# A change to a kernel

A Trainium2 kernel in raw Bass. Each change is traced through the code before it is run; then its result is given, and at the end why.

## The inputs

From the reference program:

~~~python
D_MODEL = 1024
BATCH = 1
SEQ = 1024
DEPTH = 1
RET_HEADS = 4
RET_HD = 64
GDN_HEADS = 4
GDN_HD = 128
HG_HEADS = 4
HG_HD = 64
RET_W = RET_HEADS * RET_HD
GDN_W = GDN_HEADS * GDN_HD
HG_W = HG_HEADS * HG_HD
MIX_W = RET_W + GDN_W + HG_W
CHUNK = 64
CONV_W = 4
ROPE_BASE = 10000.0
N_GROUPS = 4
EXP_PER_GROUP = 8
N_EXPERTS = N_GROUPS * EXP_PER_GROUP
TOP_K = 2
D_EXPERT = 512
MOE_BLOCK = 256
EPS = 1e-6
_SPLITS = (RET_W,) * 4 + (GDN_W,) * 3 + (GDN_HEADS, GDN_HEADS, GDN_W) + (HG_W,) * 4
IN_W = sum(_SPLITS)
_SPLIT_IDX = tuple(int(v) for v in np.cumsum(_SPLITS)[:-1])
kernel_name = 'hybrid_ret_gdn_hgrn2_hmoe'
_drawn_inputs = setup_inputs
def setup_inputs(seed: int = 0) -> dict:
    key = jax.random.key(seed)
    ks = jax.random.split(key, 20)
    f32 = jnp.float32
    def nrm(k, shape, scale):
        return jax.random.normal(k, shape, f32) * scale
    return {
        'x': nrm(ks[0], (BATCH, SEQ, D_MODEL), 1.0),
        'w_in': nrm(ks[1], (DEPTH, D_MODEL, IN_W), D_MODEL ** -0.5),
        'w_out': nrm(ks[2], (DEPTH, MIX_W, D_MODEL), MIX_W ** -0.5),
        'gdn_conv': nrm(ks[3], (DEPTH, CONV_W, 3 * GDN_W), CONV_W ** -0.5),
        'gdn_a_log': jnp.log(jax.random.uniform(ks[4], (DEPTH, GDN_HEADS), f32, 1.0, 16.0)),
        'gdn_dt_bias': nrm(ks[5], (DEPTH, GDN_HEADS), 0.5) - 2.0,
        'ret_norm': 1.0 + nrm(ks[6], (DEPTH, RET_W), 0.02),
        'gdn_norm': 1.0 + nrm(ks[7], (DEPTH, GDN_HD), 0.02),
        'hgrn_norm': 1.0 + nrm(ks[8], (DEPTH, HG_W), 0.02),
        'hgrn_lower_bounds': nrm(ks[9], (DEPTH, HG_W), 0.5),
        'attn_norm': 1.0 + nrm(ks[10], (DEPTH, D_MODEL), 0.02),
        'ffn_norm': 1.0 + nrm(ks[11], (DEPTH, D_MODEL), 0.02),
        'router_group': nrm(ks[12], (DEPTH, D_MODEL, N_GROUPS), D_MODEL ** -0.5),
        'router_expert': nrm(ks[13], (DEPTH, D_MODEL, N_EXPERTS), D_MODEL ** -0.5),
        'w_gate': nrm(ks[14], (DEPTH, N_EXPERTS, D_MODEL, D_EXPERT), D_MODEL ** -0.5),
        'w_up': nrm(ks[15], (DEPTH, N_EXPERTS, D_MODEL, D_EXPERT), D_MODEL ** -0.5),
        'w_down': nrm(ks[16], (DEPTH, N_EXPERTS, D_EXPERT, D_MODEL), D_EXPERT ** -0.5),
        'final_norm': 1.0 + nrm(ks[17], (D_MODEL,), 0.02),
    }
def setup_inputs(seed=0):
    import zlib
    import numpy as np
    out = dict(_drawn_inputs(seed))
    spreads = {}
    factors = {'ret_norm': 16.064,
     'gdn_norm': 13.272,
     'hgrn_norm': 18.575,
     'final_norm': 8.275,
     'ffn_norm': 4.179}
    for name, (base, spread) in spreads.items():
        noise = np.random.default_rng([zlib.crc32(name.encode()), seed]).standard_normal(out[name].shape)
        drawn = base * np.exp(spread * noise) if base else spread * noise
        out[name] = jnp.asarray(drawn.astype(out[name].dtype))
    for name, factor in factors.items():
        out[name] = (out[name] * factor).astype(out[name].dtype)
    return out
~~~

## The kernel

This version passes the check below. Parts that the changes do not touch are left out, as marked.

~~~python
from contextlib import ExitStack
import numpy as np
import concourse.bass as bass
from concourse import mybir
F32 = mybir.dt.float32
I32 = mybir.dt.int32
ALU = mybir.AluOpType
ACT = mybir.ActivationFunctionType
AX = mybir.AxisListType
P = 128
SEQ = 1024
DM = 1024
NT = SEQ // P
KD = DM // P
# ... lines 15 to 18 left out
GROUPS = ((1024, 384), (1408, 384), (1792, 384), (2176, 384), (3080, 512), (0, 512), (2560, 260), (2820, 260),
          (512, 512), (3592, 512))
NG = len(GROUPS)
# ... lines 22 to 30 stand in the diff
RSQRT_MAGIC = float(0x5F3759DF)
RET_GAMMA = [1.0 - 2.0 ** (-5.0 - h) for h in range(4)]
def const_layout():
    at, off = {}, 0
# ... lines 35 to 42 stand in the diff
EARLY = 128 + 8 + 8 + 8 + 48 + 8 + 2 + 288
def host_consts(given):
    at, n = const_layout()
    c = np.zeros((P, n), np.float32)
    def put(name, a):
        o, w = at[name]
        c[:, o:o + w] = np.asarray(a, np.float32).reshape(P, w)
# ... lines 50 to 71 left out
    lev = np.zeros((P, 8, P))
    for l in range(LEVELS):
        m = 2 ** l
        lev[:, l] = (p // (2 * m) == f // (2 * m)) & (p % (2 * m) < m) & (f % (2 * m) >= m)
    lev[:, 7] = p == f
    put("lev", lev)
# ... lines 78 to 86 stand in the diff
    put("g2", columns(given["ffn_norm"][0]))
    put("gm", np.concatenate([columns(given["ret_norm"][0])] + [columns(given["gdn_norm"][0])] * 4
                             + [columns(given["hgrn_norm"][0])], axis=1))
    put("conv", np.concatenate([columns(given["gdn_conv"][0, j]) for j in range(4)], axis=1))
# ... lines 91 to 100 left out
def bc(ap, n):
    return ap.unsqueeze(ap.ndim).to_broadcast(list(ap.shape) + [n])
def heads(ap, n):
    return ap.unsqueeze(1).to_broadcast([ap.shape[0], n, ap.shape[1]])
def build(nc, a, out, hn_d, h_d, y_d):
    ctx = ExitStack()
    with ctx:
        def sb(name, shape, dt=F32):
            return ctx.enter_context(nc.sbuf_tensor(name, shape, dt))
        sems = {}
        def sem(name):
            if name not in sems:
                sems[name] = ctx.enter_context(nc.semaphore(name))
            return sems[name]
        C_AT, C_N = const_layout()
        cst = sb("cst", [P, C_N])
        def cn(name):
            o, w = C_AT[name]
            return cst[:, o:o + w]
        ident = cn("ident")
        g1c, g2c, gmc, abrow, lbc = cn("g1"), cn("g2"), cn("gm"), cn("ab"), cn("lb")
# ... lines 122 to 131 left out
        used = [0]
        def part(n):
            o = used[0]
            used[0] += n
            assert used[0] <= BIG_N, used[0]
            return big[:, o:o + n]
        def three(ap, x, y):
            return ap.rearrange("p (a b) -> p a b", a=x, b=y)
# ... lines 140 to 156 left out
        S = three(part(512), 4, P)
# ... lines 158 to 170 left out
        mT = three(hE[:, 0:1024], KD, P)
        mix_used = used[0]
# ... lines 173 to 213 stand in the diff
        ssx, mx, rx, tx_ = [sc[:, 160 + NT * k:160 + NT * (k + 1)] for k in range(4)]
        dax, dae, dl, gcol, beta, gc, eG, eGL, ekd, bG, dxx = [sc[:, 8 + 4 * k:12 + 4 * k] for k in range(11)]
# ... lines 216 to 220 left out
        negA, lbv, oml = lbw[:, 0:2, :].rearrange("p a b -> p (a b)"), lbw[:, 2, :], lbw[:, 3, :]
        lbt = sb("lbt", [P, 4, 2])
# ... lines 223 to 229 stand in the diff
               "hn_stored": 32, "UT": LEVELS, "Z": LEVELS - 1, "Zs": LEVELS - 1, "dU": LEVELS - 1,
               "dT": LEVELS - 2, "tconv": 3, "cb_in": 3, "cy": 3, "cexp": 3, "cs": 3, "hKQ": 4, "tm": 2,
# ... lines 232 to 255 left out
        def _(sp):
            sp.dma_start(xin[:, :], x_view[0]).then_inc(sem("x0_loaded"), 16)
            sp.dma_start(cst[:, 0:EARLY], a["consts"][:, 0:EARLY]).then_inc(sem("early_loaded"), 16)
            def load_w(t, n, first=False):
                c0, w = GROUPS[n]
                for half in range(2):
                    if not (first and n < 2):
                        sp.wait_ge(sem("unit_used"), at("unit_used", t, 2 * n + half - 3))
# ... lines 264 to 270 left out
            def load_w_out(k0):
                sp.wait_ge(sem("x_sq"), 2)
# ... lines 273 to 277 left out
            sp.dma_start(cst[:, EARLY:], a["consts"][:, EARLY:]).then_inc(sem("consts_loaded"), 16)
            for n in range(2, NG):
                load_w(0, n)
                for t in ((1,), (2,), (3,), (4,), (5, 6), (7,), (), ())[n - 2]:
                    sp.dma_start(x_all[:, t, :], x_view[t]).then_inc(sem(f"x_all_loaded{t // 6}"), 16)
# ... lines 283 to 289 left out
            sp.wait_ge(sem("unit_used"), 2 * NG * NT)
            first_expert()
            sp.wait_ge(sem("wo"), NT)
            sp.dma_start(wexp[0][2], a["w_down"][0, 0].rearrange("(k p) n -> p k n", p=P)) \
                .then_inc(sem("down_loaded0"), 16)
            def load_matrix(m, par, e):
                name, rows = (("w_gate", "gu_loaded"), ("w_up", "gu_loaded"), ("w_down", "down_loaded"))[m]
                sp.dma_start(wexp[par][m], a[name][0, e].rearrange("(k p) n -> p k n", p=P)) \
# ... lines 298 to 304 stand in the diff
                load_matrix(2, par, e)
            sp.wait_ge(sem("blk_ready"), 1)
            pairs = sp.value_load(blki[0:1, NB_MAX:NB_MAX + 1], min_val=NB_MIN // 2, max_val=NB_MAX // 2)
            second = sp.value_load(blki[0:1, 1:2], min_val=0, max_val=NE - 1)
            sp.wait_ge(sem("idx_seen"), 2)
# ... lines 310 to 314 left out
            sp.wait_ge(sem("slots_ready"), 1)
# ... lines 316 to 324 stand in the diff
            t_ = nc.tensor
            E = Engine(pe, "pe_chain", 0)
            def transposes(bank, blocks, name):
# ... lines 328 to 340 left out
            def project(t, n, nxt, k0, k1):
                c0, w = GROUPS[n]
# ... lines 343 to 364 left out
            def mixer(i, nxt):
# ... lines 366 to 389 left out
                t_.matmul(ps[5][:, 0:4], cn("tri"), gcol, start=True, stop=True).then_inc(sem("Gsum"), 1)
# ... lines 391 to 426 left out
                for l in range(1, LEVELS):
                    E.wait("UT", i, l)
                    each_head(0, A, U, "Z")
                    if l <= 4:
# ... lines 431 to 436 left out
                        for q in range(2):
                            rows = slice(64 * q, 64 * q + 64)
                            for m in range(2):
                                lev = 2 * (l - 1) + m
# ... lines 441 to 515 left out
            pe.wait_ge(sem("picked"), 1)
# ... lines 517 to 561 stand in the diff
                gate_up(2 * q - 1, q - 1, 1)
                x_block(2 * q, q, 0)
                pe.wait_ge(sem("y0_ready"), 2 * q - 1)
                pe.wait_ge(sem("y1_ready"), 2 * q - 1)
# ... lines 566 to 569 left out
                pe.wait_ge(sem("y0_ready"), 2 * q)
                pe.wait_ge(sem("y1_ready"), 2 * q)
# ... lines 572 to 574 left out
            pe.wait_ge(sem("y0_ready"), last_pair * 2 + 1)
            pe.wait_ge(sem("y1_ready"), last_pair * 2 + 1)
            down(last_pair * 2, last_pair, 0)
            h_block(last_pair * 2 + 1)
            pe.wait_ge(sem("y0_ready"), last_pair * 2 + 2)
            pe.wait_ge(sem("y1_ready"), last_pair * 2 + 2)
            down(last_pair * 2 + 1, last_pair, 1)
        @block.scalar
        def _(act):
            s = nc.scalar
            E = Engine(act, "act_chain", ACT_LINKS)
            def copy_group(t, n):
                c0, w = GROUPS[n]
                E.wait("unit_used", t, 2 * n + 2)
                s.activation(pj[:, c0:c0 + w], ps[6 + n % 2][:, 0:w], ACT.Copy).then_inc(sem("proj_copied"), 1)
            def mixer(i, nxt):
# ... lines 591 to 594 left out
                for k in range(3):
                    E.wait("tconv", i, k + 1)
                    s.activation(cb[:, 4 * k:4 * k + 4, 3:131], b4(k), ACT.Copy).then_inc(sem("cb_in"), 1)
# ... lines 598 to 600 left out
                s.activation(hr, ps[3][:, :], ACT.Copy).then_inc(sem("hraw"), 1)
                E.wait("tr", i)
                s.activation(rqT, b4(4), ACT.Copy).then_inc(sem("rqT"), 1)
# ... lines 604 to 608 left out
                s.activation(gt[:, 768:1024], pj[:, C_HG:C_HG + 256], ACT.Tanh, scale=0.5).then_inc(sem("gexp"), 1)
# ... lines 610 to 612 left out
                def conv_tanh(part_):
                    E.wait("cy", i, part_ + 1)
                    c4 = slice(4 * part_, 4 * part_ + 4)
                    s.activation(ce12[:, c4, :], cy[:, c4, :], ACT.Tanh).then_inc(sem("cexp"), 1)
# ... lines 617 to 620 left out
                s.activation(ce[:, 0:1024], cy[:, 0:8, :], ACT.Square).then_inc(sem("csq"), 1)
# ... lines 622 to 630 left out
                s.activation(eGL, b4(0)[:, :, P - 1], ACT.Exp).then_inc(sem("gam"), 1)
                E.wait("rOU", i)
                s.activation(obuf[:, 0:256], ps[1][:, 0:256], ACT.Copy).then_inc(sem("r_out"), 1)
                group(3)
                E.wait("tkh", i)
                s.activation(khT, b4(3), ACT.Copy).then_inc(sem("khT"), 1)
# ... lines 637 to 647 left out
                s.activation(hkT, ps[3][:, 0:256], ACT.Copy).then_inc(sem("hkT"), 1)
                E.wait("hOU", i)
                s.activation(obuf[:, 768:1024], ps[1][:, 0:256], ACT.Copy, scale=0.5).then_inc(sem("h_out"), 1)
                E.wait("wT", i)
                s.activation(nwT, b4(0), ACT.Copy, scale=-1.0).then_inc(sem("nwT"), 1)
# ... lines 653 to 657 left out
                s.activation(vn, b4(4), ACT.Copy).then_inc(sem("vn"), 1)
                E.wait("od", i)
                s.activation(hQ[:, 0:1024], obuf, ACT.Square).then_inc(sem("o_sq"), 1)
                group(8)
                E.wait("h_ready", i)
                s.activation(hnb, hbuf[:, :], ACT.Square, accum_out=ss2).then_inc(sem("h_sq"), 1)
                group(9)
                E.wait("rt", i)
                s.activation(lg[:, i, :], ps[5][:, 32:68], ACT.Copy).then_inc(sem("logits"), 1)
            act.wait_ge(sem("x0_loaded"), 16)
            s.activation(x_junk, xin[:, :], ACT.Square, accum_out=ssx[:, 0:1]).then_inc(sem("x_sq"), 1)
# ... lines 669 to 685 left out
            mixer(NT - 1, False)
# ... lines 687 to 742 stand in the diff
            E = Engine(dve, "dve_chain", DVE_LINKS)
            link = E.link
            def tt(o, x, y, op):
                return v.tensor_tensor(o, x, y, op)
# ... lines 747 to 753 left out
            def seq(ins):
                chain[0] += 1
                ins.then_inc(sem("route_chain"), 1)
                dve.wait_ge(sem("route_chain"), chain[0])
            def pick(t0, t1):
# ... lines 759 to 767 left out
                elt, first, second, both = [x[:, at_, :] for x in (el, oh1, oh2, cnd)]
# ... lines 769 to 776 left out
                seq(v.scalar_tensor_tensor(elt, first, -BIG, elt, ALU.mult, ALU.add))
                seq(v.reduce_max(m2_[:, at_], elt, AX.X))
                first_of(second, elt, m2_[:, at_], NE)
# ... lines 780 to 786 stand in the diff
            def x_norm(t0, t1):
                link(v.tensor_scalar(mx[:, t0:t1], ssx[:, t0:t1], 1.0 / DM, EPS, ALU.mult, ALU.add))
                rsqrt(mx[:, t0:t1], rx[:, t0:t1], tx_[:, t0:t1])
# ... lines 790 to 793 left out
            def x_gain(t):
                E.wait("tx", t)
                tt(xnT[:, 0:4, :], b4(6), bc(g1c[:, 0:4], P), ALU.mult)
                tt(xnT[:, 4:8, :], b4(7), bc(g1c[:, 4:8], P), ALU.mult).then_inc(sem("xnT"), 1)
            def mixer(i, nxt, nxt2):
# ... lines 799 to 837 left out
                v.tensor_copy(gBr, bc(gcol, P)).then_inc(sem("gBr"), 1)
# ... lines 839 to 867 left out
                tt(khat, b4(3), bc(rqk[:, 4:8], P), ALU.mult).then_inc(sem("khat"), 1)
# ... lines 869 to 877 left out
                tt(Dg, Dg, heads(cn("pos_low"), 4), ALU.add).then_inc(sem("Dg"), 1)
                E.wait("vtok", i)
                tt(vb, b4(4), bc(beta, P), ALU.mult).then_inc(sem("vb"), 1)
                E.wait("hln", i)
                for j in range(2):
                    last = v.tensor_tensor_scan(hG[:, j, :], cn("ones"), he[:, j * P:(j + 1) * P], 0.0, ALU.mult,
                                                ALU.add)
# ... lines 885 to 896 left out
                tt(A, A, bc(beta, P), ALU.mult).then_inc(sem("A"), 1)
# ... lines 898 to 904 left out
                tt(U, U, heads(ident, 4), ALU.add).then_inc(sem("UT"), 1)
                E.wait("hexp", i)
                hE3, hQ3 = three(hE, LEVELS, 256), three(hQ, LEVELS, 256)
                def h_queries_keys(l):
                    lev = slice(2 * l - 2, min(2 * l, LEVELS))
# ... lines 910 to 914 left out
                    tt(hE3[:, lev, :], hE3[:, lev, :], heads(he[:, 256:512], n), ALU.mult).then_inc(sem("hKQ"), 1)
                h_queries_keys(1)
                for l in range(1, LEVELS):
                    E.wait("Z", i, l)
                    tt(Zs, b4(0), heads(cn("lev")[:, l * P:(l + 1) * P], 4), ALU.mult).then_inc(sem("Zs"), 1)
                    if l <= 3:
                        h_queries_keys(l + 1)
                    if l <= 4:
# ... lines 923 to 925 left out
                        lev = 2 * (l - 1)
# ... lines 927 to 960 left out
                tt(od, od, bc(sg4, P), ALU.mult).then_inc(sem("od"), 1)
# ... lines 962 to 978 left out
                tt(mT[:, 4:8, :], b4(2), bc(gmc[:, 4:8], P), ALU.mult).then_inc(sem("mT"), 1)
# ... lines 980 to 995 left out
                tt(mT[:, 4:8, :], b4(3), bc(g2c[:, 4:8], P), ALU.mult).then_inc(sem("h2T"), 1)
# ... lines 997 to 1028 left out
            v.engine_nop().then_inc(sem("r_shift"), 1)
            seq(tt(mrun[:, NT, :], mrun[:, NT - 1, :], cnd[:, NT - 1, :], ALU.add))
            v.engine_nop().then_inc(sem("picked"), 1)
# ... lines 1032 to 1035 left out
            seq(v.reciprocal(m1, m1))
            seq(tt(w12[:, 0, :], gm, m1, ALU.mult))
# ... lines 1038 to 1046 stand in the diff
            seq(v.tensor_scalar(base, base, float(BLK), None, ALU.mult))
            seq(tt(rk, ps[0][:, 0:256].rearrange("p (a b) -> p a b", a=NT), heads(base, NT), ALU.add))
            for k, oh in enumerate((oh1, oh2)):
                seq(tt(el, oh, rk, ALU.mult))
                seq(v.reduce_sum(dst[:, k, :], el, AX.X))
# ... lines 1052 to 1102 stand in the diff
                swiglu(2 * q - 1)
# ... lines 1104 to 1107 left out
                y_right(2 * q - 1, q - 1, 1)
            swiglu(last_pair * 2 + 1)
# ... lines 1110 to 1115 stand in the diff
                ins.then_inc(sem("comb_chain"), 1)
                dve.wait_ge(sem("comb_chain"), cc[0])
            def normed(t):
                dve.wait_ge(sem("c_sq"), t + 2)
# ... lines 1120 to 1142 stand in the diff
                    pool.wait_ge(sem("xsc"), i + 2)
                    pool.sem_inc(sem("pool_gate"), 1)
                    pool.dma_start(xin[:, :], x_view[i + 2]).then_inc(sem("x_loaded"), 16)
                E.wait("rot", i)
                pool.sem_inc(sem("pool_gate"), 1)
# ... lines 1148 to 1151 left out
                g.tensor_tensor(rqX, rqT[:, 0:2, :], three(cn("xi"), 2, P), ALU.mult).then_inc(sem("rqX"), 1)
                pool.wait_ge(sem("hbuf_free"), i + 1)
                pool.sem_inc(sem("pool_gate"), 1)
                pool.dma_start(hbuf[:, :], x_view[i]).then_inc(sem("xres_loaded"), 16)
                E.wait("gam", i)
                E.wait("khat", i)
# ... lines 1158 to 1164 stand in the diff
                E.wait("hn_ready", i)
                pool.sem_inc(sem("pool_gate"), 1)
                pool.dma_start(hn_v[i], hnb).then_inc(sem("hn_stored"), 16)
                E.wait("hn_stored", i)
                pool.sem_inc(sem("hbuf_free"), 1)
# ... lines 1170 to 1173 left out
            pool.sem_inc(sem("hbuf_free"), 1)
# ... lines 1175 to 1177 left out
                E.end()
            for i in range(NT - 2, NT):
# ... lines 1180 to 1215 stand in the diff
def kernel(**inputs):
# ... lines 1217 to 1225 left out
    for name, arr in given.items():
        arrays[f"in_{name}"] = arr
        aps[name] = nc.dram_tensor(f"in_{name}", arr.shape, _mybir.dt.from_np(arr.dtype), kind="ExternalInput").ap()
# ... lines 1229 to 1235 stand in the diff
~~~

## The check

Each version is built for the chip and then run in the instruction-level simulator with its race detector on. The run must end, and the outputs must be finite and agree with the reference within bounds. A version can fail by a data race, a semaphore race, a deadlock, NaN or inf, wrong values, a read of memory that it has not written, or a refusal by the build. The simulator fills memory that was never written with NaN and refuses most reads of bytes that still belong to an earlier tile. The race detector takes semaphore waits and drains, with what follows from them, as order. Queue order serves between TensorE's matmuls and transposes, except in the row-tile case below; on another engine it does not order a compute instruction's write after an earlier compute instruction's read, whatever the distance. It also counts as data races, when nothing orders them, two engines on one PSUM bank and 32-partition quadrant, reads included; two matmuls from different row tiles of one tiling mode into one bank and quadrant; and two Pool instructions in which different Q7 cores both read or both write the same 16 partitions, the cores being counted from each operand's start partition. A wait on an engine's compute instruction covers its earlier compute instructions. Most reads of SBUF or PSUM bytes last written under another tensor's name are refused, padding included.

## Change 1, to the kernel above

~~~diff
--- before.py
+++ after.py
@@ -22,9 +22,16 @@
 KH = 4
 NE, NGRP, EPG, DE = 32, 4, 8, 512
 KE = DE // P
-BLK = 128
-NB_MAX = 48
-NB_MIN = 16
+TG = 32
+CT = P // TG
+BLK = 96
+NG_B = BLK // TG
+HC = DE // CT
+YC = DM // CT
+NB_MAX = 54
+NB_MIN = 22
+N_GR = NB_MAX * NG_B
+N_CAP = 11
 EPS = 1e-6
 BIG = 1e30
 LEVELS = 7
@@ -35,8 +42,8 @@
     for name, n in (("ident", 128), ("g1", 8), ("g2", 8), ("gm", 8), ("conv", 48), ("ab", 8), ("lb", 2),
                     ("wr", 288), ("tri", 128), ("dmat", 512), ("xi", 256), ("zeta", 256), ("rdec", 2),
                     ("pair", 128), ("neg_up", 128), ("pos_low", 128), ("m0neg", 128), ("m0negT", 128),
-                    ("lev", 8 * 128), ("ones", 128), ("stri", 128), ("iota", 32), ("biota", NB_MAX), ("pcol", 1),
-                    ("c128", 8)):
+                    ("lev", 8 * 128), ("ones", 128), ("stri", 128), ("iota", 32), ("giota", N_GR), ("pcol", 1),
+                    ("c128", 8), ("caps", N_CAP), ("pmod", 128), ("jcol", 1), ("padcol", 1)):
         at[name] = (off, n)
         off += n
     return at, off
@@ -78,9 +85,13 @@
     put("m0negT", -lev[:, 0])
     put("m0neg", -lev[:, 0].T)
     put("iota", np.broadcast_to(np.arange(32) - 64, (P, 32)))
-    put("biota", np.broadcast_to(np.arange(NB_MAX), (P, NB_MAX)))
+    put("giota", np.broadcast_to(np.arange(N_GR), (P, N_GR)))
     put("pcol", np.arange(P))
-    put("c128", np.broadcast_to(np.arange(8) * BLK, (P, 8)))
+    put("c128", np.broadcast_to(np.arange(8) * P, (P, 8)))
+    put("caps", np.broadcast_to(np.arange(N_CAP) * BLK, (P, N_CAP)))
+    put("pmod", np.broadcast_to(np.arange(P) % TG, (P, P)))
+    put("jcol", np.arange(P) // TG - CT)
+    put("padcol", np.full(P, 4 * CT * SEQ))
     def columns(a):
         return np.asarray(a).reshape(-1, P).T
     put("g1", columns(given["attn_norm"][0]))
@@ -173,41 +184,48 @@
         x_all = wout.rearrange("p a b -> p (a b)").rearrange("p (t d) -> p t d", t=NT)
         x_junk = hE[:, 0:DM]
         used[0] = 0
-        wexp = [[three(part(4096), KD, DE), three(part(4096), KD, DE), three(part(4096), KE, DM)] for _ in range(2)]
-        xg = [part(DM) for _ in range(2)]
-        xT = three(part(DM), KD, P)
-        eg = part(DE)
-        hact = part(DE)
-        hT = three(part(DE), KE, P)
-        yo = [part(DM) for _ in range(2)]
+        wexp, wgu = [], []
+        for _ in range(2):
+            both = part(8192)
+            wgu.append(both.rearrange("p (m k n) -> p m k n", m=2, k=KD))
+            wexp.append([three(both[:, 0:4096], KD, DE), three(both[:, 4096:8192], KD, DE), three(part(4096), KE, DM)])
+        xg = [part(NG_B * YC) for _ in range(2)]
+        xT = three(part(KD * BLK), KD, BLK)
+        eg = three(part(NG_B * HC), NG_B, HC)
+        hact = three(part(NG_B * HC), NG_B, HC)
+        hT = three(part(NG_B * P), NG_B, P)
+        yo = [part(NG_B * YC) for _ in range(2)]
+        used[0] = 31232
         moe_used = used[0]
         el, oh1, oh2, cnd, rk = [three(part(256), NT, 32) for _ in range(5)]
         goh, gex = [three(part(NGRP * NT), NT, NGRP) for _ in range(2)]
         gm, m1, m2_, e2, ri = [part(NT) for _ in range(5)]
         cnt, nblk, incl, base = [part(NE) for _ in range(4)]
         cmp_ = part(NB_MAX * 32)
-        count_row = part(P)
         in_pos = three(part(2 * NT * P), 2 * NT, P)
-        in_blk = three(part(2 * NT * NB_MAX), 2 * NT, NB_MAX)
-        posi, blockn = [part(2 * NT).bitcast(I32) for _ in range(2)]
-        posf, blockf = [part(2 * NT) for _ in range(2)]
-        tokf = part(NT)
+        in_grp = three(part(2 * NT * N_GR), 2 * NT, N_GR)
+        in_wgt = three(part(2 * NT * N_GR), 2 * NT, N_GR)
+        posi, groupn = [part(2 * NT).bitcast(I32) for _ in range(2)]
+        posf, groupf, tokf = [part(2 * NT) for _ in range(3)]
+        padf, rowf = [part(N_GR) for _ in range(2)]
+        padi = part(N_GR).bitcast(I32)
+        used[0] = 42000
+        slots = part(N_GR).bitcast(I32)
+        wslot = part(N_GR)
+        w12, dst = [three(part(2 * NT), 2, NT) for _ in range(2)]
+        dsti = three(part(2 * NT).bitcast(I32), 2, NT)
+        blkt = part(NB_MAX + 2)
+        blki = part(NB_MAX + 2).bitcast(I32)
+        yrows = part(N_GR).bitcast(I32)
         used[0] = 0
-        cm_y1 = [part(DM) for _ in range(NT)]
-        cm_y2 = [part(DM) for _ in range(NT)]
+        cm_y = [part(2 * DM) for _ in range(NT)]
         assert used[0] <= 2 * 3 * 4096
         used[0] = moe_used
         cm_h = three(part(NT * DM), NT, DM)
         fgain = part(DM)
         mrun = sb("mrun", [P, NT + 1, 32])
-        w12 = sb("w12", [P, 2, NT])
-        dst = sb("dst", [P, 2, NT])
-        dsti = sb("dsti", [P, 2, NT], I32)
-        blkt = sb("blkt", [P, NB_MAX + 2])
-        blki = sb("blki", [P, NB_MAX + 2], I32)
-        slots = sb("slots", [P, NB_MAX], I32)
-        zrow = mrun[:, 0:NT, :].rearrange("p a b -> p (a b)")
-        idxs = [sb(f"idx{k}", [P, 1], I32) for k in range(2)]
+        idxs = [sb(f"idx{k}", [P, NG_B], I32) for k in range(2)]
+        ydst = [sb(f"ydst{k}", [P, NG_B], I32) for k in range(2)]
         ps = [ctx.enter_context(nc.psum_tensor(f"ps{k}", [P, 512], F32)) for k in range(8)]
         def b4(k):
             return ps[k][:, :].rearrange("p (a b) -> p a b", a=4)
@@ -223,7 +241,10 @@
         w_view = a["w_in"][0].rearrange("(k p) n -> p k n", p=P)
         x_view = a["x"][0].rearrange("(t p) d -> t p d", p=P)
         hn_v = hn_d.rearrange("(t p) d -> t p d", p=P)
-        h_v = h_d.rearrange("(t p) d -> t p d", p=P)
+        h_v = h_d[0:SEQ, :].rearrange("(t p) d -> t p d", p=P)
+        hn_q = hn_d.rearrange("t (j d) -> (t j) d", j=CT)
+        y_q = y_d.rearrange("t (j d) -> (t j) d", j=CT)
+        y_v = y_d.rearrange("(t p k) d -> t p (k d)", p=P, k=2)
         out_v = out[0].rearrange("(t p) d -> t p d", p=P)
         rot_v = a["rotary"].rearrange("(t p) d -> t p d", p=P)
         PER = {"unit_used": 2 * NG, "proj_copied": NG, "x_loaded": 16, "xres_loaded": 16, "rot_loaded": 16,
@@ -298,7 +319,7 @@
                     .then_inc(sem(f"{rows}{par}"), 16)
             def load_expert(b, par):
                 e = sp.value_load(blki[0:1, bass.ds(b, 1)], min_val=0, max_val=NE - 1)
-                sp.wait_ge(sem("gu_done"), b - 1)
+                sp.wait_ge(sem("gu_done"), NG_B * b - NG_B)
                 load_matrix(0, par, e)
                 load_matrix(1, par, e)
                 sp.wait_ge(sem("down_done"), b - 1)
@@ -316,9 +337,12 @@
             sp.wait_ge(sem("hn_stored"), 32 * NT)
             sp.dma_start(cm_h, h_d.rearrange("(t p) d -> p t d", p=P)).then_inc(sem("ch_loaded"), 16)
             sp.dma_start(fgain, a["final_norm"].partition_broadcast(P)).then_inc(sem("gain_loaded"), 16)
+            sp.wait_ge(sem("y_added"), 1)
+            for t in range(NT):
+                sp.dma_start(cm_y[t], y_v[t]).then_inc(sem(f"y_loaded{t}"), 16)
             for t in range(NT):
                 sp.wait_ge(sem("c_out"), t + 1)
-                sp.dma_start(out_v[t], cm_y1[t]).then_inc(sem("out_stored"), 16)
+                sp.dma_start(out_v[t], cm_y[t][:, 0:DM]).then_inc(sem("out_stored"), 16)
             sp.wait_ge(sem("out_stored"), 16 * NT)
         @block.tensor
         def _(pe):
@@ -517,45 +541,54 @@
             t_.matmul(ps[0][:, 0:256], cn("stri"), cnd, start=True, stop=False)
             t_.matmul(ps[0][:, 0:256], cn("ones"), mrun[:, 0:NT, :], start=False, stop=True)
             t_.matmul(ps[1][:, 0:32], cn("ones"), mrun[:, NT, :], start=True, stop=True).then_inc(sem("ranks"), 1)
-            for k in range(2 * NT):
-                if k % NT == 0:
-                    pe.wait_ge(sem("dst_ready"), k // NT + 1)
-                last = t_.matmul(ps[2][:, 0:NB_MAX], in_pos[:, k, :], in_blk[:, k, :], start=k == 0,
-                                 stop=k == 2 * NT - 1)
-            last.then_inc(sem("slots_summed"), 1)
+            for name, bank, rows, done in (("dst_ready", 2, in_grp, "slots_summed"), ("wgt_ready", 3, in_wgt, "weights_summed")):
+                for k in range(2 * NT):
+                    if k % NT == 0:
+                        pe.wait_ge(sem(name), k // NT + 1)
+                    last = t_.matmul(ps[bank][:, 0:N_GR], in_pos[:, k, :], rows[:, k, :], start=k == 0,
+                                     stop=k == 2 * NT - 1)
+                last.then_inc(sem(done), 1)
             pe.wait_ge(sem("blk_ready"), 1)
             pairs = pe.value_load(blki[0:1, NB_MAX:NB_MAX + 1], min_val=NB_MIN // 2, max_val=NB_MAX // 2)
             last_pair = pe.value_load(blki[0:1, NB_MAX + 1:NB_MAX + 2], min_val=NB_MIN // 2 - 1,
                                       max_val=NB_MAX // 2 - 1)
             def x_block(b, q, par):
-                pe.wait_ge(sem(f"tok_loaded{par}"), q * 16 + 16)
-                for k in range(KD):
+                pe.wait_ge(sem(f"tok_loaded{par}"), q * 16 * NG_B + 16 * NG_B)
+                for k in range(2 * NG_B):
                     last = t_.transpose(ps[k // 4][:, (k % 4) * P:(k % 4 + 1) * P], xg[par][:, k * P:(k + 1) * P],
                                         ident)
                 last.then_inc(sem("xt_done"), 1)
-            def gate_up(b, q, par):
+            def gate_up(b, q, par, first=False):
                 pe.wait_ge(sem("xT_ready"), b + 1)
+                if first:
+                    pe.wait_ge(sem("wslot_ready"), 1)
                 pe.wait_ge(sem(f"gu_loaded{par}"), q * 32 + 32)
-                for m, name in enumerate(("g_done", "gu_done")):
+                for t in range(NG_B):
+                    c0 = (t % 2) * 2 * HC
                     for k in range(KD):
-                        last = t_.matmul(ps[2 + m][:, :], xT[:, k, :], wexp[par][m][:, k, :], start=k == 0,
-                                         stop=k == KD - 1)
-                    last.then_inc(sem(name), 1)
+                        for j in range(CT):
+                            last = t_.matmul(ps[2 + t // 2][TG * j:TG * (j + 1), c0:c0 + 2 * HC],
+                                             xT[:, k, TG * t:TG * (t + 1)], wgu[par][:, :, k, HC * j:HC * (j + 1)],
+                                             start=k == 0, stop=k == KD - 1)
+                    last.then_inc(sem("gu_done"), 1)
             def h_block(b):
-                pe.wait_ge(sem("hact_ready"), b + 1)
-                for k in range(KE):
-                    last = t_.transpose(ps[4][:, k * P:(k + 1) * P], hact[:, k * P:(k + 1) * P], ident)
+                pe.wait_ge(sem("hact_ready"), NG_B * b + NG_B)
+                for t in range(NG_B):
+                    last = t_.transpose(ps[4][:, t * P:(t + 1) * P], hact[:, t, :], ident)
                 last.then_inc(sem("ht_done"), 1)
             def down(b, q, par):
                 pe.wait_ge(sem("hT_ready"), b + 1)
                 pe.wait_ge(sem(f"down_loaded{par}"), q * 16 + 16)
-                for n in range(2):
+                for t in range(NG_B):
+                    c0 = (t % 2) * YC
                     for k in range(KE):
-                        last = t_.matmul(ps[5 + n][:, :], hT[:, k, :], wexp[par][2][:, k, n * 512:(n + 1) * 512],
-                                         start=k == 0, stop=k == KE - 1)
+                        for j in range(CT):
+                            last = t_.matmul(ps[5 + t // 2][TG * j:TG * (j + 1), c0:c0 + YC],
+                                             hT[:, t, TG * k:TG * (k + 1)],
+                                             wexp[par][2][:, k, YC * j:YC * (j + 1)], start=k == 0, stop=k == KE - 1)
                 last.then_inc(sem("down_done"), 1)
             x_block(0, 0, 0)
-            gate_up(0, 0, 0)
+            gate_up(0, 0, 0, True)
             x_block(1, 0, 1)
             h_block(0)
             with pe.Fori(1, pairs) as q:
@@ -687,56 +720,43 @@
             act.wait_ge(sem("r_shift"), 1)
             s.activation(gex, gex, ACT.Exp)
             s.activation(e2, e2, ACT.Exp).then_inc(sem("r_exp"), 1)
-            act.wait_ge(sem("y_zeroed"), 16 * NT)
             act.wait_ge(sem("blk_ready"), 1)
             pairs = act.value_load(blki[0:1, NB_MAX:NB_MAX + 1], min_val=NB_MIN // 2, max_val=NB_MAX // 2)
             last_pair = act.value_load(blki[0:1, NB_MAX + 1:NB_MAX + 2], min_val=NB_MIN // 2 - 1,
                                       max_val=NB_MAX // 2 - 1)
-            act.sem_inc(sem("y_stored0"), 16)
-            act.sem_inc(sem("y_stored1"), 16)
+            act.sem_inc(sem("y_free0"), 1)
+            act.sem_inc(sem("y_free1"), 1)
             act.sem_inc(sem("y0_ready"), 1)
             act.sem_inc(sem("y1_ready"), 1)
             def silu_tanh(b):
-                act.wait_ge(sem("g_done"), b + 1)
-                s.activation(eg, ps[2][:, :], ACT.Tanh, scale=0.5).then_inc(sem("eg"), 1)
+                for t in range(NG_B):
+                    act.wait_ge(sem("gu_done"), NG_B * b + t + 1)
+                    c0 = (t % 2) * 2 * HC
+                    s.activation(eg[:, t, :], ps[2 + t // 2][:, c0:c0 + HC], ACT.Tanh, scale=0.5).then_inc(sem("eg"), 1)
             def h_copy(b):
                 act.wait_ge(sem("ht_done"), b + 1)
-                s.activation(hT, b4(4), ACT.Copy).then_inc(sem("hT_ready"), 1)
+                s.activation(hT, three(ps[4][:, 0:NG_B * P], NG_B, P), ACT.Copy).then_inc(sem("hT_ready"), 1)
             def y_left(b, q, par):
                 act.wait_ge(sem("down_done"), b + 1)
-                act.wait_ge(sem(f"y_stored{par}"), q * 16 + 16)
+                act.wait_ge(sem(f"y_free{par}"), q + 1)
                 s.activation(yo[par][:, 0:512], ps[5][:, :], ACT.Copy).then_inc(sem("y0_ready"), 1)
-            def y_store(b, par):
-                act.wait_ge(sem("y0_ready"), b + 2)
-                act.wait_ge(sem("y1_ready"), b + 2)
-                act.dma_start(y_d[bass.ds(b * BLK, BLK), :], yo[par]).then_inc(sem(f"y_stored{par}"), 16)
             silu_tanh(0)
             h_copy(0)
             with act.Fori(1, pairs) as q:
                 silu_tanh(2 * q - 1)
                 y_left(2 * q - 2, q - 1, 0)
                 h_copy(2 * q - 1)
-                y_store(2 * q - 2, 0)
                 silu_tanh(2 * q)
                 y_left(2 * q - 1, q - 1, 1)
                 h_copy(2 * q)
-                y_store(2 * q - 1, 1)
             silu_tanh(last_pair * 2 + 1)
             y_left(last_pair * 2, last_pair, 0)
             h_copy(last_pair * 2 + 1)
-            y_store(last_pair * 2, 0)
             y_left(last_pair * 2 + 1, last_pair, 1)
-            y_store(last_pair * 2 + 1, 1)
-            def scaled(t):
-                act.wait_ge(sem("c_root"), t // 2 + 1)
-                for o in (t, t + 1):
-                    s.activation(cm_y2[o], cm_h[:, o, :], ACT.Copy, scale=rx[:, o:o + 1]).then_inc(sem("c_scaled"), 1)
             for t in range(NT):
                 act.wait_ge(sem("c_sum"), t + 1)
-                s.activation(cm_y1[t], cm_h[:, t, :], ACT.Square, accum_out=ssx[:, t:t + 1]).then_inc(sem("c_sq"), 1)
-                if t >= 3 and t % 2 == 1:
-                    scaled(t - 3)
-            scaled(NT - 2)
+                s.activation(cm_y[t][:, 0:DM], cm_h[:, t, :], ACT.Square, accum_out=ssx[:, t:t + 1]) \
+                    .then_inc(sem("c_sq"), 1)
         @block.vector
         def _(dve):
             v = nc.vector
@@ -780,7 +800,6 @@
                 seq(tt(e2[:, at_], m2_[:, at_], m1[:, at_], ALU.subtract))
                 seq(tt(both, first, second, ALU.add))
             def count_before():
-                dve.wait_ge(sem("y_zeroed"), 16 * NT)
                 seq(v.memset(mrun[:, 0, :], 0.0))
                 for t in range(NT - 1):
                     seq(tt(mrun[:, t + 1, :], mrun[:, t, :], cnd[:, t, :], ALU.add))
@@ -1038,9 +1057,9 @@
             seq(tt(w12[:, 1, :], w12[:, 0, :], e2, ALU.mult))
             dve.wait_ge(sem("ranks"), 1)
             seq(v.tensor_copy(cnt, ps[1][:, 0:32]))
-            c8 = cmp_[:, 0:256].rearrange("p (a b) -> p a b", a=32)
-            seq(tt(c8, bc(cnt, 8), heads(cn("c128"), 32), ALU.is_gt))
-            seq(v.reduce_sum(nblk, c8, AX.X))
+            caps = three(cmp_[:, 0:NE * N_CAP], NE, N_CAP)
+            seq(tt(caps, bc(cnt, N_CAP), heads(cn("caps"), NE), ALU.is_gt))
+            seq(v.reduce_sum(nblk, caps, AX.X))
             seq(v.tensor_scalar(nblk[:, 0:1], nblk[:, 0:1], 1.0, None, ALU.max))
             seq(v.tensor_tensor_scan(incl, cn("ones")[:, 0:32], nblk, 0.0, ALU.mult, ALU.add))
             seq(tt(base, incl, nblk, ALU.subtract))
@@ -1052,51 +1071,76 @@
             dsf = dst[:, :, :].rearrange("p a b -> p (a b)")
             seq(v.tensor_copy(dsti[:, :, :].rearrange("p a b -> p (a b)"), dsf))
             dsi = dsti[:, :, :].rearrange("p a b -> p (a b)")
-            v.tensor_scalar(posi, dsi, BLK - 1, None, ALU.bitwise_and)
-            seq(v.tensor_scalar(blockn, dsi, BLK.bit_length() - 1, None, ALU.logical_shift_right))
-            v.tensor_copy(blockf, blockn)
+            v.tensor_scalar(posi, dsi, TG - 1, None, ALU.bitwise_and)
+            seq(v.tensor_scalar(groupn, dsi, TG.bit_length() - 1, None, ALU.logical_shift_right))
+            v.tensor_copy(groupf, groupn)
+            seq(v.tensor_scalar(tokf[:, 0:NT], cn("c128"), cn("pcol"), 2.0, ALU.add, ALU.mult))
+            v.tensor_scalar(tokf[:, NT:], tokf[:, 0:NT], 2.0, None, ALU.add)
+            seq(v.tensor_scalar(tokf[:, 0:NT], tokf[:, 0:NT], 1.0, None, ALU.add))
             seq(v.tensor_copy(posf, posi))
-            v.tensor_scalar(tokf, cn("c128"), cn("pcol"), None, ALU.add)
-            v.tensor_scalar(posf, posf, 1.0, None, ALU.add)
-            seq(v.tensor_tensor_scan(count_row, cn("ones"), cn("ones"), 0.0, ALU.mult, ALU.add))
-            seq(tt(in_blk, heads(cn("biota"), 2 * NT), bc(blockf, NB_MAX), ALU.is_equal))
-            for k in range(2):
-                seq(tt(in_blk[:, k * NT:(k + 1) * NT, :], in_blk[:, k * NT:(k + 1) * NT, :], bc(tokf, NB_MAX),
-                       ALU.mult))
-            for k in range(2):
-                tt(in_pos[:, k * NT:(k + 1) * NT, :], heads(count_row, NT), bc(posf[:, k * NT:(k + 1) * NT], P),
-                   ALU.is_equal).then_inc(sem("dst_ready"), 1)
-            c48 = cmp_.rearrange("p (a b) -> p a b", a=NB_MAX)
-            seq(tt(c48, heads(incl, NB_MAX), bc(cn("biota"), NE), ALU.is_le))
-            seq(v.reduce_sum(blkt[:, 0:NB_MAX], c48, AX.X))
+            for k in range(2 * NT):
+                v.tensor_scalar(in_pos[:, k, :], cn("pmod"), posf[:, k:k + 1], None, ALU.is_equal)
+                last = v.tensor_scalar(in_grp[:, k, :], cn("giota"), groupf[:, k:k + 1], tokf[:, k:k + 1],
+                                       ALU.is_equal, ALU.mult)
+                if k % NT == NT - 1:
+                    last.then_inc(sem("dst_ready"), 1)
+            biota = cn("giota")[:, 0:NB_MAX]
+            c54 = cmp_.rearrange("p (a b) -> p a b", a=NB_MAX)
+            seq(tt(c54, heads(incl, NB_MAX), bc(biota, NE), ALU.is_le))
+            seq(v.reduce_sum(blkt[:, 0:NB_MAX], c54, AX.X))
             seq(v.tensor_scalar(blkt[:, 0:NB_MAX], blkt[:, 0:NB_MAX], float(NE - 1), None, ALU.min))
-            seq(v.tensor_scalar(cmp_[:, 0:NB_MAX // 2], cn("biota")[:, 0:NB_MAX // 2], 2.0, incl[:, NE - 1:NE],
+            seq(v.tensor_scalar(cmp_[:, 0:NB_MAX // 2], biota[:, 0:NB_MAX // 2], 2.0, incl[:, NE - 1:NE],
                                 ALU.mult, ALU.is_lt))
             seq(v.reduce_sum(blkt[:, NB_MAX:NB_MAX + 1], cmp_[:, 0:NB_MAX // 2], AX.X))
             seq(v.tensor_scalar(blkt[:, NB_MAX + 1:NB_MAX + 2], blkt[:, NB_MAX:NB_MAX + 1], -1.0, None, ALU.add))
             v.tensor_copy(blki[:, :], blkt[:, :]).then_inc(sem("blk_ready"), 1)
             dve.wait_ge(sem("slots_summed"), 1)
-            v.tensor_copy(slots[:, :], ps[2][:, 0:NB_MAX]).then_inc(sem("slots_ready"), 1)
+            rows = ps[2][:, 0:N_GR]
+            seq(v.tensor_scalar(padf, rows, 0.0, cn("padcol"), ALU.is_equal, ALU.mult))
+            seq(v.scalar_tensor_tensor(rowf, rows, float(CT), padf, ALU.mult, ALU.add))
+            seq(v.tensor_scalar(yrows[:, :], rowf, cn("jcol"), None, ALU.add))
+            seq(v.tensor_scalar(slots[:, :], yrows[:, :], 3, None, ALU.logical_shift_right))
+            seq(v.tensor_scalar(slots[:, :], slots[:, :], 2, None, ALU.logical_shift_left))
+            seq(v.tensor_scalar(padi, yrows[:, :], 3, None, ALU.bitwise_and))
+            v.tensor_tensor(slots[:, :], slots[:, :], padi, ALU.bitwise_or).then_inc(sem("slots_ready"), 1)
+            wsc = w12[:, :, :].rearrange("p a b -> p (a b)")
+            for k in range(2 * NT):
+                last = v.tensor_scalar(in_wgt[:, k, :], cn("giota"), groupf[:, k:k + 1], wsc[:, k:k + 1], ALU.is_equal,
+                                       ALU.mult)
+                if k % NT == NT - 1:
+                    last.then_inc(sem("wgt_ready"), 1)
             dve.wait_ge(sem("blk_ready"), 1)
             pairs = dve.value_load(blki[0:1, NB_MAX:NB_MAX + 1], min_val=NB_MIN // 2, max_val=NB_MAX // 2)
             last_pair = dve.value_load(blki[0:1, NB_MAX + 1:NB_MAX + 2], min_val=NB_MIN // 2 - 1,
                                       max_val=NB_MAX // 2 - 1)
             def x_gain2(b):
                 dve.wait_ge(sem("xt_done"), b + 1)
-                tt(xT[:, 0:4, :], b4(0), bc(g2c[:, 0:4], P), ALU.mult)
-                tt(xT[:, 4:8, :], b4(1), bc(g2c[:, 4:8], P), ALU.mult).then_inc(sem("xT_ready"), 1)
+                gains = bc(g2c.rearrange("p (j c) -> p c j", c=2), TG)
+                for t in range(NG_B):
+                    c0 = (t % 2) * 2 * P
+                    last = tt(xT[:, :, TG * t:TG * (t + 1)].rearrange("p (j c) n -> p c j n", c=2),
+                              ps[t // 2][:, c0:c0 + 2 * P].rearrange("p (c j n) -> p c j n", c=2, j=CT), gains, ALU.mult)
+                last.then_inc(sem("xT_ready"), 1)
             def swiglu(b):
-                dve.wait_ge(sem("eg"), b + 1)
-                v.scalar_tensor_tensor(eg, eg, 1.0, ps[2][:, :], ALU.add, ALU.mult).then_inc(sem("swiglu_step"), 1)
-                dve.wait_ge(sem("swiglu_step"), b + 1)
-                dve.wait_ge(sem("gu_done"), b + 1)
-                v.scalar_tensor_tensor(hact, eg, 0.5, ps[3][:, :], ALU.mult, ALU.mult) \
-                    .then_inc(sem("hact_ready"), 1)
+                for t in range(NG_B):
+                    c0, bank = (t % 2) * 2 * HC, ps[2 + t // 2]
+                    dve.wait_ge(sem("eg"), NG_B * b + t + 1)
+                    v.scalar_tensor_tensor(eg[:, t, :], eg[:, t, :], 1.0, bank[:, c0:c0 + HC], ALU.add, ALU.mult) \
+                        .then_inc(sem("swiglu_step"), 1)
+                    dve.wait_ge(sem("swiglu_step"), NG_B * b + t + 1)
+                    v.scalar_tensor_tensor(hact[:, t, :], eg[:, t, :], wslot[:, bass.ds(b * NG_B + t, 1)],
+                                           bank[:, c0 + HC:c0 + 2 * HC], ALU.mult, ALU.mult) \
+                        .then_inc(sem("hact_ready"), 1)
             def y_right(b, q, par):
                 dve.wait_ge(sem("down_done"), b + 1)
-                dve.wait_ge(sem(f"y_stored{par}"), q * 16 + 16)
-                v.tensor_copy(yo[par][:, 512:1024], ps[6][:, :]).then_inc(sem("y1_ready"), 1)
+                dve.wait_ge(sem(f"y_free{par}"), q + 1)
+                v.tensor_copy(yo[par][:, 512:], ps[6][:, 0:YC]).then_inc(sem("y1_ready"), 1)
+            v.memset(xg[0], 0.0)
+            v.memset(xg[1], 0.0).then_inc(sem("x_cleared"), 1)
             x_gain2(0)
+            dve.wait_ge(sem("weights_summed"), 1)
+            seq(v.tensor_scalar(wslot[:, :], ps[3][:, 0:N_GR], 0.5, None, ALU.mult))
+            v.engine_nop().then_inc(sem("wslot_ready"), 1)
             swiglu(0)
             x_gain2(1)
             with dve.Fori(1, pairs) as q:
@@ -1110,6 +1154,7 @@
             y_right(last_pair * 2, last_pair, 0)
             y_right(last_pair * 2 + 1, last_pair, 1)
             dve.wait_ge(sem("ch_loaded"), 16)
+            dve.wait_ge(sem("gain_loaded"), 16)
             cc = [0]
             def cseq(ins):
                 cc[0] += 1
@@ -1120,23 +1165,20 @@
                 two = slice(t, t + 2)
                 cseq(v.tensor_scalar(mx[:, two], ssx[:, two], 1.0 / DM, EPS, ALU.mult, ALU.add))
                 rsqrt(mx[:, two], rx[:, two], tx_[:, two], cseq)
-                v.engine_nop().then_inc(sem("c_root"), 1)
+                for o in (t, t + 1):
+                    v.scalar_tensor_tensor(cm_y[o][:, 0:DM], cm_h[:, o, :], rx[:, o:o + 1], fgain, ALU.mult, ALU.mult) \
+                        .then_inc(sem("c_out"), 1)
             for t in range(NT):
-                dve.wait_ge(sem(f"rows_loaded{t}"), 32)
+                dve.wait_ge(sem(f"y_loaded{t}"), 16)
                 hrow = cm_h[:, t, :]
-                cseq(v.scalar_tensor_tensor(hrow, cm_y1[t], w12[:, 0, t:t + 1], hrow, ALU.mult, ALU.add))
-                v.scalar_tensor_tensor(hrow, cm_y2[t], w12[:, 1, t:t + 1], hrow, ALU.mult, ALU.add) \
-                    .then_inc(sem("c_sum"), 1)
+                cseq(tt(hrow, hrow, cm_y[t][:, 0:DM], ALU.add))
+                tt(hrow, hrow, cm_y[t][:, DM:2 * DM], ALU.add).then_inc(sem("c_sum"), 1)
                 if t >= 2 and t % 2 == 0:
                     normed(t - 2)
             normed(NT - 2)
         @block.gpsimd
         def _(pool):
             g = nc.gpsimd
-            g.memset(zrow, 0.0).then_inc(sem("zeros"), 1)
-            pool.wait_ge(sem("zeros"), 1)
-            spare = y_d[NB_MIN * BLK:, :].rearrange("(p a) (h c) -> p (a h) c", p=P, c=256)
-            rows = spare.shape[1] // NT
             E = Engine(pool, "pool_chain", 1)
             def mixer(i, nxt, nxt2):
                 if nxt2:
@@ -1158,7 +1200,6 @@
                 g.tensor_tensor(kdec, khat, bc(ekd, P), ALU.mult)
                 E.link(g.tensor_tensor(bG, beta, eG, ALU.mult))
                 g.tensor_tensor(kb, khat, bc(bG, P), ALU.mult).then_inc(sem("keys"), 1)
-                pool.dma_start(spare[:, bass.ds(i * rows, rows), :], heads(zrow, rows)).then_inc(sem("y_zeroed"), 16)
                 E.wait("h_ready", i)
                 pool.sem_inc(sem("pool_gate"), 1)
                 pool.dma_start(h_v[i], hbuf[:, :]).then_inc(sem("hn_stored"), 16)
@@ -1180,36 +1221,50 @@
                 E.start(i)
                 mixer(i, i < NT - 1, False)
                 E.end()
-            pool.wait_ge(sem("y_zeroed"), 16 * NT)
+            pool.wait_ge(sem("x_cleared"), 1)
             pool.wait_ge(sem("slots_ready"), 1)
             pool.wait_ge(sem("hn_stored"), 32 * NT)
             def gather(b, par, first):
                 if not first:
                     pool.wait_ge(sem("xt_done"), b - 1)
-                g.tensor_copy(idxs[par][:, :], slots[:, bass.ds(b, 1)]).then_inc(sem("idx_ready"), 1)
+                g.tensor_copy(idxs[par][:, :], slots[:, bass.ds(b * NG_B, NG_B)]).then_inc(sem("idx_ready"), 1)
                 pool.wait_ge(sem("idx_ready"), b + 1)
                 pool.sem_inc(sem("idx_seen"), 1)
-                g.indirect_dma_start(xg[par], None, hn_d, bass.IndirectOffsetOnAxis(ap=idxs[par][:, :], axis=0)) \
-                    .then_inc(sem(f"tok_loaded{par}"), 16)
+                for t in range(NG_B):
+                    g.indirect_dma_start(xg[par][:, t * YC:(t + 1) * YC], None, hn_q,
+                                         bass.IndirectOffsetOnAxis(ap=idxs[par][:, t:t + 1], axis=0),
+                                         bounds_check=CT * SEQ - 1, oob_is_err=False).then_inc(sem(f"tok_loaded{par}"), 16)
+            def add_rows(b, q, par):
+                pool.wait_ge(sem("y0_ready"), b + 2)
+                pool.wait_ge(sem("y1_ready"), b + 2)
+                g.tensor_copy(ydst[par][:, :], yrows[:, bass.ds(b * NG_B, NG_B)]).then_inc(sem("ydst_ready"), 1)
+                pool.wait_ge(sem("ydst_ready"), b + 1)
+                pool.sem_inc(sem("pool_gate"), 1)
+                for t in range(NG_B):
+                    g.indirect_dma_start(y_q, bass.IndirectOffsetOnAxis(ap=ydst[par][:, t:t + 1], axis=0),
+                                         yo[par][:, t * YC:(t + 1) * YC], None, bounds_check=2 * CT * SEQ - 1,
+                                         oob_is_err=False).then_inc(sem(f"y_sent{par}"), 16)
+            def rows_added(q, par):
+                pool.wait_ge(sem(f"y_sent{par}"), q * 16 * NG_B + 16 * NG_B)
+                pool.sem_inc(sem(f"y_free{par}"), 1)
             gather(0, 0, True)
             gather(1, 1, True)
             pool.wait_ge(sem("blk_ready"), 1)
             pairs = pool.value_load(blki[0:1, NB_MAX:NB_MAX + 1], min_val=NB_MIN // 2, max_val=NB_MAX // 2)
+            last_pair = pool.value_load(blki[0:1, NB_MAX + 1:NB_MAX + 2], min_val=NB_MIN // 2 - 1,
+                                        max_val=NB_MAX // 2 - 1)
             with pool.Fori(1, pairs) as q:
                 gather(2 * q, 0, False)
+                add_rows(2 * q - 2, q - 1, 0)
                 gather(2 * q + 1, 1, False)
-            pool.wait_ge(sem("y_stored0"), pairs * 16 + 16)
-            pool.wait_ge(sem("y_stored1"), pairs * 16 + 16)
-            pool.sem_inc(sem("idx_seen"), 1)
-            for t in range(NT):
-                for k, rows in enumerate((cm_y1, cm_y2)):
-                    g.indirect_dma_start(rows[t], None, y_d,
-                                         bass.IndirectOffsetOnAxis(ap=dsti[:, k, t:t + 1], axis=0)) \
-                        .then_inc(sem(f"rows_loaded{t}"), 16)
-            pool.wait_ge(sem("gain_loaded"), 16)
-            for t in range(NT):
-                pool.wait_ge(sem("c_scaled"), t + 1)
-                g.tensor_tensor(cm_y1[t], cm_y2[t], fgain, ALU.mult).then_inc(sem("c_out"), 1)
+                rows_added(q - 1, 0)
+                add_rows(2 * q - 1, q - 1, 1)
+                rows_added(q - 1, 1)
+            add_rows(last_pair * 2, last_pair, 0)
+            rows_added(last_pair, 0)
+            add_rows(last_pair * 2 + 1, last_pair, 1)
+            rows_added(last_pair, 1)
+            pool.sem_inc(sem("y_added"), 1)
 IN_NAMES = ("x", "w_in", "w_out", "gdn_conv", "gdn_a_log", "gdn_dt_bias", "ret_norm", "gdn_norm", "hgrn_norm",
             "hgrn_lower_bounds", "attn_norm", "ffn_norm", "router_group", "router_expert", "w_gate", "w_up", "w_down",
             "final_norm")
@@ -1229,7 +1284,7 @@
     out = nc.dram_tensor("out_0", (1, SEQ, DM), F32, kind="ExternalOutput").ap()
     hn_d = nc.dram_tensor("hn_rows", (SEQ, DM), F32, kind="Internal").ap()
     h_d = nc.dram_tensor("h_rows", (SEQ, DM), F32, kind="Internal").ap()
-    y_d = nc.dram_tensor("y_rows", (NB_MAX * BLK, DM), F32, kind="Internal").ap()
+    y_d = nc.dram_tensor("y_rows", (2 * SEQ, DM), F32, kind="Internal").ap()
     build(nc, aps, out, hn_d, h_d, y_d)
     r = _run(nc, [arrays], core_ids=[0])
     return r.results[0]["out_0"]
~~~

### Trace

1. Hunks in order.
- Constants: `TG=32`, `CT=4`, `BLK=96`, `NG_B=3`, `HC=128`, `YC=256`, `NB_MAX=54`, `NB_MIN=22`, `N_GR=162`, `N_CAP=11`.
- `const_layout`, `put`: `giota`, `caps`, `pmod`, `jcol`, `padcol`.
- Layout of `big`: `wgu`, smaller `xT`, `eg`, `hact`, `hT`, `yo`; routing arrays from 31232; persistent arrays from 42000; `cm_y`.
- Views `hn_q`, `y_q`, `y_v`; `y_d` becomes (2048, 1024).
- SP: `gu_done` threshold, `y_added`, `y_loaded{t}`, stores from `cm_y`.
- PE: two slot sums into banks 2 and 3; expert matmuls with 32-row outputs at partitions 32j, in banks 2, 3, 5, 6.
- ACT: three tanh per block, `y_free`, no stores, no second scaling.
- DVE: new slot arithmetic, `wslot`, per-group `swiglu`, new combine.
- Pool: no zeroing; bounded gathers, scatters `add_rows`, `rows_added`.

2. Do the block counts fit? The worst case is at most floor((2048 + 32·95)/96) = 53 blocks, or 54 when made even. The minimum is ceil(2048/96) = 22. `caps` runs 0, 96, ..., 960, so a count of 1024 gives 11 blocks, 1056 rows. The constants hold.

3. Is the slot arithmetic right? `tokf` is 2·tok+1 for the first choice and 2·tok+2 for the second. The line `rowf = 4·rows + padf`, plus `jcol` = j−4, gives `yrows` = 4·(2·tok+k)+j. Then `>>3`, `<<2`, `| (yrows & 3)` gives 4·tok+j, a row of `hn_q`. An empty slot has 16384−4+j, above `2 * CT * SEQ - 1` = 8191; its slot index is 8188+j, above 4095. Both are skipped by the bounds. As formulas these are sound.

4. Where do those arrays lie? Below 31232: 2·12288 = 24576, `xg` 1536, `xT` 768, `eg`, `hact`, `hT` 384 each, `yo` 1536, in all 29568, which fits.
From 31232: 1280 (el to rk), 64 (goh, gex), 40, 128, 1728 (`cmp_`), 2048 (`in_pos`), 2592 and 2592 (`in_grp`, `in_wgt`), total 10472, so 41704. The two integer arrays end at 41736, `posf`, `groupf`, `tokf` at 41784. `padf` is 41784–41946, `rowf` 41946–42108, `padi` 42108–42270. But `used[0] = 42000` puts `slots` at 42000–42162 and `wslot` at 42162–42324.
So `rowf` and `padi` overlap `slots`. `rowf` is dead once `yrows` is written. `padi` is not: `seq(v.tensor_scalar(padi, yrows[:, :], 3, ...))` comes after both shifts and overwrites columns 108–161 of `slots`. The final `bitwise_or` leaves j there, that is token 0. Blocks 36 and above would gather the wrong token. This is a wrong-value fault where the routing makes more than 36 blocks; the drawn counts are not on the page. `wslot` is written after `padi` is dead, and is unharmed.

5. Does the gather order hold? `x_cleared` follows the second memset, and Pool waits on it before either gather. `seq` waits on later DVE instructions, so the first memset is covered too. Three DMAs each add 16 to `tok_loaded0`; PE waits 48 for q=0 and 96 for q=1, full counts each time. Padding rows hold zero or older finite rows. This part closes.

6. Are the new matmul operands legal? `xT[:, k, 32t:32t+32]` is [128, 32]; the moving operand `wgu[par][:, :, k, 128j:128j+128]` has 2·128 = 256 columns; the output is [32, 256] at partitions 0, 32, 64 or 96. K is 128, so there is a single row tile and queue order serves among the matmuls. `start=k == 0` clears one bank × one quadrant. Group t=0 has finished in bank 2 before t=1 starts there, and data is kept when bits are cleared (the Trainium skill, PSUM page). Accumulation is right.

7. Who else uses bank 2 while PE works? In `gate_up`, the loop `for t in range(NG_B)` maps t=0 to `ps[2]` columns 0–255, t=1 to `ps[2]` columns 256–511, t=2 to `ps[3]` columns 0–255. After each t, `last.then_inc(sem("gu_done"), 1)`. PE has no wait between t=0 and t=1.
For b=0, ACT does `act.wait_ge(sem("gu_done"), NG_B * b + t + 1)`, that is 1 at t=0, then `s.activation(eg[:, 0, :], ps[2][:, 0:128], ACT.Tanh, ...)`, over all 128 partitions. Meanwhile PE may issue the t=1 matmuls into `ps[2]`, quadrants 0 to 3. The columns differ but bank and quadrants are the same.
Is there any edge from the t=1 matmuls to the read, or back? ACT would have to wait for `gu_done` ≥ 2; it waits for 1. PE would have to wait for `eg`; it waits for nothing until `x_block` and `h_block`, after t=2. The left-out lines lie outside `gate_up` and `silu_tanh`, which are printed whole. No order exists.
The Trainium skill's PSUM page says that the collision is by bank × quadrant, not address, and that disjoint columns do not help; the check counts it as a data race.

8. Is there a second pair? DVE waits `eg` ≥ 1 and reads `ps[2][:, 0:128]` and `ps[2][:, 128:256]` for t=0. It is unordered with PE's t=1 writes, and also with ACT's t=1 tanh on `ps[2][:, 256:384]`, since ACT waits only on `gu_done` ≥ 2. Reads against reads count too. The same repeats in every block.

9. The other banks. `down` signals only after t=2, and `y_left` and `y_right` read banks 5 and 6 separately, so they are clean. `x_gain2` waits for the whole `xt_done`. Bank 3 holds weights until `wslot_ready`, which the first `gate_up` awaits.

10. Do the tail semaphores balance? `y_free0` starts at 1 from ACT and Pool adds one per pair; the copies wait q+1. `y_added` comes after both full scatter counts, then SP loads `cm_y`. No cycle appears here.

11. Two faults stand. The bank 2 conflict of steps 7 and 8 exists at block 0 on every schedule, since no wait separates the accesses. The overlap of step 4 needs blocks from 36 up and shows only at the final comparison. The forecast is that the race detector reports bank 2 shared by TensorE and ScalarE or VectorE.

Verdict before the run: it fails with a data race (chance of passing: 4 in 100).

### Result

The version failed with a data race.

~~~text
PsumBankConflict: PSUM bank conflict (core 0): Activation READ(ps2) and the earlier PE WRITE(ps2) both use PSUM bank 2, partitions 0-31, and nothing orders them: the earlier instruction is PE instruction #2730 and engine Activation is only synchronized with PE instructions through #2721.
Prior Instruction I-1399 :  PE Matmult out=[dt.float32@ps2_set+256:[[512, 32], [1, 256]]] in=[dt.float32@big_set+1024:[[45400, 128], [4096, 2], [1, 128]], dt.float32@big_set+26336:[[45400, 128], [1, 32]]] start_tensor_calc=False stop_tensor_calc=False tile_size=(128, 32) tile_position=(0, 0) 
Current Instruction I-2306 : ACT Activation wait:S[gu_done]>=1 out=[dt.float32@big_set+26880:[[45400, 128], [1, 128]]] in=[dt.float32@ps2_set:[[512, 128], [1, 128]], 0, 0.5, 0] func=ActivationFunctionType.Tanh  update:S[eg]++1
~~~

## Trying a fix

Steps 7 and 8 found this fault: ACT's tanh I-2306 reads `ps2` columns 0-127 after `gu_done` ≥ 1, known to PE #2721, while #2730 writes columns 256-511. A repair must give each group its own bank; 2, 3 and the idle 7 need no wait. Step 4's `padi` and unordered `tokf` also get mended.

~~~diff
--- before.py
+++ after.py
@@ -28,4 +28,5 @@
 NG_B = BLK // TG
 HC = DE // CT
+GU_BANKS = (2, 3, 7)
 YC = DM // CT
 NB_MAX = 54
@@ -209,5 +210,5 @@
         posf, groupf, tokf = [part(2 * NT) for _ in range(3)]
         padf, rowf = [part(N_GR) for _ in range(2)]
-        padi = part(N_GR).bitcast(I32)
+        padi = padf.bitcast(I32)
         used[0] = 42000
         slots = part(N_GR).bitcast(I32)
@@ -565,8 +566,7 @@
                 pe.wait_ge(sem(f"gu_loaded{par}"), q * 32 + 32)
                 for t in range(NG_B):
-                    c0 = (t % 2) * 2 * HC
                     for k in range(KD):
                         for j in range(CT):
-                            last = t_.matmul(ps[2 + t // 2][TG * j:TG * (j + 1), c0:c0 + 2 * HC],
+                            last = t_.matmul(ps[GU_BANKS[t]][TG * j:TG * (j + 1), 0:2 * HC],
                                              xT[:, k, TG * t:TG * (t + 1)], wgu[par][:, :, k, HC * j:HC * (j + 1)],
                                              start=k == 0, stop=k == KD - 1)
@@ -732,6 +732,5 @@
                 for t in range(NG_B):
                     act.wait_ge(sem("gu_done"), NG_B * b + t + 1)
-                    c0 = (t % 2) * 2 * HC
-                    s.activation(eg[:, t, :], ps[2 + t // 2][:, c0:c0 + HC], ACT.Tanh, scale=0.5).then_inc(sem("eg"), 1)
+                    s.activation(eg[:, t, :], ps[GU_BANKS[t]][:, 0:HC], ACT.Tanh, scale=0.5).then_inc(sem("eg"), 1)
             def h_copy(b):
                 act.wait_ge(sem("ht_done"), b + 1)
@@ -1076,5 +1075,5 @@
             v.tensor_copy(groupf, groupn)
             seq(v.tensor_scalar(tokf[:, 0:NT], cn("c128"), cn("pcol"), 2.0, ALU.add, ALU.mult))
-            v.tensor_scalar(tokf[:, NT:], tokf[:, 0:NT], 2.0, None, ALU.add)
+            seq(v.tensor_scalar(tokf[:, NT:], tokf[:, 0:NT], 2.0, None, ALU.add))
             seq(v.tensor_scalar(tokf[:, 0:NT], tokf[:, 0:NT], 1.0, None, ALU.add))
             seq(v.tensor_copy(posf, posi))
@@ -1124,5 +1123,5 @@
             def swiglu(b):
                 for t in range(NG_B):
-                    c0, bank = (t % 2) * 2 * HC, ps[2 + t // 2]
+                    c0, bank = 0, ps[GU_BANKS[t]]
                     dve.wait_ge(sem("eg"), NG_B * b + t + 1)
                     v.scalar_tensor_tensor(eg[:, t, :], eg[:, t, :], 1.0, bank[:, c0:c0 + HC], ALU.add, ALU.mult) \
~~~

Each group has a bank of its own, and `h_block` waits for all three `hact_ready` counts, so bank reuse is likely ordered by the left-out loop lines. Bank 7's projection reads precede `picked`. `padi` now reuses dead `padf`, clear of `slots`, with no change of space. The main risk is a fault later than block 0, in the scatters or the combine, which the first one hid. Passing is more likely than not. Chance of passing: 72 in 100.

The patched version passed the check.

The run confirms that the three groups, in banks 2, 3 and 7, no longer conflict; it was not run on a chip. The patch cures the fault and keeps all of the change. "A repair must give each group its own bank" is too strong: PE could wait for the readers before t=1. The `padi` and `tokf` hunks were not tested alone; the failing run passed `tokf` unreported. Bank reuse rests partly on guessed left-out lines.

## Why change 1 failed

The deciding rule, from the check and the Trainium skill's PSUM page, is that bank × quadrant counts, not the address. Before the change, gate filled bank 2 and up filled bank 3, so the tanh read bank 2 while PE wrote bank 3. On hardware the results are at risk wherever the two accesses overlap in time: the page measures this pairing as an error with mostly wrong read data.

The trace in hindsight. The forecast was right. Step 7 decided it.

Step 5 is false in its reason: "`seq` waits on later DVE instructions, so the first memset is covered too". `seq` makes DVE wait, not Pool, and the next `seq` follows `x_gain2(0)`, which itself needs the gather. The first memset is covered because Pool's wait on `x_cleared`, raised by the second memset, covers DVE's earlier instructions.

Step 4's overlap recounts correctly, but the failing run stopped before it could show. The patched version does not have it: `padi` now lies on `padf`, 41784–41946, below the start of `slots` at 42000.

The result settles step 7's pair; no run tested step 8's pairs alone.

To carry over. When a change splits one accumulation into groups that are signalled one by one, check that a group still being written, or read by another engine, shares no PSUM bank and quadrant with a group already released to a reader, unless a wait orders the two accesses; disjoint columns do not separate them.
